# A change to a kernel

A Trainium2 kernel in Tile. Each change is traced through the code before it is run; then its result is given, and at the end why.

## The inputs

From the reference program:

~~~python
D_MODEL = 1024
BATCH = 1
SEQ = 2048
DEPTH = 1
DEC_BATCH = 1
DEC_SEQ = 64
PAST_LEN = 4096
CHUNK = 64
D_MIX = D_MODEL
D_DELTA = D_MIX // 2
D_POOL = D_MIX - D_DELTA
N_DHEADS = 4
HEAD_DIM = D_DELTA // N_DHEADS
D_QKV = 3 * D_DELTA
CONV_W = 4
POOL_WINDOWS = (2, 4, 8, 16)
N_POOL_GROUPS = len(POOL_WINDOWS)
POOL_GROUP = D_POOL // N_POOL_GROUPS
POOL_HIST = max(POOL_WINDOWS) - 1
D_IN = D_QKV + D_DELTA + 2 * N_DHEADS + D_POOL
D_FF = -(-8 * D_MODEL // (3 * 256)) * 256
EPS = 1e-6
kernel_name = "hybrid_gdn_pool_stream_step"
_drawn_inputs = setup_inputs
def setup_inputs(seed: int = 0) -> dict:
    key = jax.random.key(seed)
    ks = jax.random.split(key, 24)
    nrm = lambda k, shape, s: jax.random.normal(k, shape, jnp.float32) * s
    dt = jnp.exp(jax.random.uniform(ks[8], (DEPTH, N_DHEADS), jnp.float32, np.log(1e-3), np.log(0.1)))
    return {
        "x_prompt": nrm(ks[0], (BATCH, SEQ, D_MODEL), 1.0),
        "x_sample": nrm(ks[1], (DEC_BATCH, DEC_SEQ, D_MODEL), 1.0),
        "state_conv": nrm(ks[2], (DEPTH, DEC_BATCH, CONV_W - 1, D_QKV), 1.0),
        "state_delta": nrm(ks[3], (DEPTH, DEC_BATCH, N_DHEADS, HEAD_DIM, HEAD_DIM), 0.3),
        "state_pool": nrm(ks[4], (DEPTH, DEC_BATCH, POOL_HIST, D_POOL), 1.0),
        "norm1_w": 1.0 + nrm(ks[5], (DEPTH, D_MODEL), 0.05),
        "w_in": nrm(ks[6], (DEPTH, D_MODEL, D_IN), D_MODEL ** -0.5),
        "conv_w": nrm(ks[7], (DEPTH, CONV_W, D_QKV), CONV_W ** -0.5),
        "a_log": jnp.log(jax.random.uniform(ks[9], (DEPTH, N_DHEADS), jnp.float32, 1.0, 16.0)),
        "dt_bias": dt + jnp.log(-jnp.expm1(-dt)),
        "onorm_w": 1.0 + nrm(ks[10], (DEPTH, HEAD_DIM), 0.05),
        "pool_w": nrm(ks[11], (DEPTH, N_POOL_GROUPS, POOL_GROUP, POOL_GROUP), POOL_GROUP ** -0.5),
        "pool_scale": 1.0 + nrm(ks[12], (DEPTH, D_POOL), 0.1),
        "w_out": nrm(ks[13], (DEPTH, D_MIX, D_MODEL), D_MIX ** -0.5),
        "norm2_w": 1.0 + nrm(ks[14], (DEPTH, D_MODEL), 0.05),
        "w_gate": nrm(ks[15], (DEPTH, D_MODEL, D_FF), D_MODEL ** -0.5),
        "w_up": nrm(ks[16], (DEPTH, D_MODEL, D_FF), D_MODEL ** -0.5),
        "w_down": nrm(ks[17], (DEPTH, D_FF, D_MODEL), D_FF ** -0.5),
        "normf_w": 1.0 + nrm(ks[18], (D_MODEL,), 0.05),
    }
def setup_inputs(seed=0):
    import zlib
    import numpy as np
    out = dict(_drawn_inputs(seed))
    spreads = {}
    factors = {'onorm_w': 2.68}
    for name, (base, spread) in spreads.items():
        noise = np.random.default_rng([zlib.crc32(name.encode()), seed]).standard_normal(out[name].shape)
        drawn = base * np.exp(spread * noise) if base else spread * noise
        out[name] = __import__('jax').numpy.asarray(drawn.astype(out[name].dtype))
    for name, factor in factors.items():
        out[name] = (out[name] * factor).astype(out[name].dtype)
    return out
~~~

## The kernel

This version passes the check below. Parts that the changes do not touch are left out, as marked.

~~~python
import collections
import heapq
from contextlib import ExitStack
import concourse.bass as bass
import concourse.tile as tile
from concourse import mybir
from concourse._compat import with_exitstack
F16 = mybir.dt.float16
BF16 = mybir.dt.bfloat16
F32 = mybir.dt.float32
F32R = mybir.dt.float32r
AF = mybir.ActivationFunctionType
# ... lines 13 to 15 left out
P = 128
D = 1024
KT = D // P
SEQ = 2048
DEC = 64
NTOK = SEQ + DEC
C = 128
NF = 22
EPS = 1e-6
NH = 4
WIN = (2, 4, 8, 16)
HP = 15
PB = (512, 512, 512, 512)
NB = tuple(n + (DEC if j == 0 else 0) for j, n in enumerate(PB))
T0 = tuple(sum(NB[:j]) for j in range(len(NB)))
NBLK = len(PB)
MB = max(NB)
SO = PB[0] + 3
PSO = PB[0] + HP
# ... lines 35 to 38 left out
PX = PB[0] + 2 * HP + DEC
# ... lines 40 to 47 left out
class Machine:
# ... lines 49 to 51 left out
        self.nc, self.ops, self.seen, self.boost, self.n = nc, [], {}, 0, 0
# ... lines 53 to 56 left out
        self.wire = 0.0
# ... lines 58 to 61 left out
    def span(ap):
        size = mybir.dt.size(ap.dtype)
# ... lines 64 to 66 left out
        if ap.space == DRAM:
            W = t.shape[-1]
# ... lines 69 to 72 left out
        W = pat[0][0]
        row, lo = divmod(off, W)
# ... lines 75 to 81 left out
    def note(self, eng, name, args, kw):
# ... lines 83 to 87 left out
        first = "out" if "out" in kw else 0
# ... lines 89 to 110 left out
    def tile(self, name, tag, bufs, early, behind):
        self.tiles[name] = [tag, False, 0, 0.0, early]
        if behind:
            self.slots.setdefault(tag, [])
            self.later[tag] = bufs
        else:
            self.slots.setdefault(tag, [0.0] * bufs)
        self.queue.setdefault(tag, collections.deque()).append(name)
# ... lines 119 to 139 left out
        ps = any(x.space == PSUM for x in ins + [out])
# ... lines 141 to 248 left out
    def pick(self, ready, t):
        others = sorted(x for x in ready if x[2].kind != "r")
        if others:
            first = others[0]
            held = self.last == "r" and len(others) < len(ready) and t < min(x[2].ready + HOLD[x[0] >= 0] for x in others)
            if held:
                first = min(x for x in ready if x[2].kind == "r")
            ready.remove(first)
            heapq.heapify(ready)
            return first[2]
        return heapq.heappop(ready)[2]
    def run(self, op, t):
        op.start = t
        if op.eng == "tensor":
# ... lines 263 to 265 left out
            elif kind == "r":
                if op.ready <= free:
                    op.start = max(op.ready, free - (0.028 if self.last == "h" else 0.081))
                op.occ, op.lat = op.occ + 0.087, op.lat + 0.087
            elif self.last == "h":
                op.occ, op.lat = op.occ + 0.054, op.lat + 0.054
            else:
                op.occ, op.lat = op.occ + 0.02, op.lat + 0.02
            self.at, self.last = op.start, kind
# ... lines 275 to 281 stand in the diff
                other = "gpsimd" if op.eng == "vector" else "vector"
                more = min(max(self.busy[other] - t, 0.0), op.occ)
                op.occ, op.lat = op.occ + more, op.lat + more
                self.busy[op.eng] = t + op.occ
            self.free[op.eng] = t + op.occ
    def done(self, p, q):
        if p.eng == q.eng and p.eng != "sync":
            return p.start + (0.0 if p.eng == "tensor" else p.lat + self.OWN[p.eng] if id(p) in q.reads else p.occ)
# ... lines 290 to 292 left out
class Engine:
    def __init__(self, machine, eng):
        self.machine, self.eng = machine, eng
    def __getattr__(self, name):
        return lambda *args, **kw: self.machine.note(self.eng, name, args, kw)
class Pool:
    def __init__(self, machine, pool, early=False, behind=False):
        self.machine, self.pool, self.early, self.behind = machine, pool, early, behind
    def tile(self, shape, dtype, tag, name=None, bufs=1):
        t = self.pool.tile(shape, dtype, tag=tag, name=name, bufs=bufs)
        self.machine.tile(t.tensor.name, (id(self.pool), tag), bufs, self.early, self.behind)
        return t
@with_exitstack
def hybrid_kernel(ctx, tc, a, o):
    nc = machine = Machine(tc.nc)
    act = nc.scalar.activation
    tt = nc.vector.tensor_tensor
# ... lines 310 to 315 left out
    def mm(out, lhsT, rhs, start, stop, **kw):
        nc.tensor.matmul(out, lhsT, rhs, start=start, stop=stop, **kw)
        n = 1
        for d in out.shape[1:]:
            n *= d
        cost(n, rhs.dtype)
# ... lines 322 to 325 left out
        def __init__(self, gen, after=0.0, hot=False):
# ... lines 327 to 363 left out
    def pool(name, where=ctx, early=False, behind=False, **kw):
        return Pool(machine, where.enter_context(tc.tile_pool(name=name, bufs=1, **kw)), early, behind)
    cpool, wpool, opool = pool("cpool"), pool("wpool"), pool("opool")
# ... lines 367 to 371 left out
    cp1, gp = pool("cp1", p1, True), pool("gp", p1, True)
    x2d = dpool.tile([KT, P, NTOK], F32, tag="x2d", name="x2d")
    wpd = dpool.tile([KT, P, 512], F32, tag="wpd", name="wpd")
    od = dpool.tile([KT, P, PB[-2]], F32, tag="od", name="od")
    wsd = {"win": dpool.tile([21, 2, P, 1024], F32, tag="wnd", name="wnd"),
           "wout": dpool.tile([KT, 2, P, 1024], F32, tag="wod", name="wod")}
    gsd = {nm: dpool.tile([NF, P, 1024], F32, tag=f"g{nm}", name=f"g{nm}") for nm in KEEP}
    hpd = dpool.tile([NB2, 7, 4, P, N2], F32, tag="hpd", name="hpd")
    def psmm(name):
        if banks:
            banks.append(banks.pop(0))
        tag, n = banks[-1] if banks else ("mm", PSM)
        return psp.tile([P, 512], F32, tag=tag, name=name, bufs=n)
    psg = psmm
    def bank(i, name):
# ... lines 387 to 400 stand in the diff
    nc.vector.memset(onec, 1.0)
    qeps = cpool.tile([P, 1], F32, tag="qeps", name="qeps")
# ... lines 403 to 408 stand in the diff
        win = [("win", m) for m in range(21)]
        at = 5 + 4 * OUT_AFTER
        if j < NBLK - 1:
            plan += win[:at] + ([("wout", m) for m in range(KT)] if j else []) + win[at:]
        else:
            plan += win[:9] + win[17:] + win[9:17]
    plan += [("wout", m, i) for i in range(2) for m in range(KT)]
# ... lines 416 to 428 left out
    for op in order:
        if op[0] == "gu":
            plan.append(("gu", op[2]))
        else:
            plan += [("dn", m, *groups[op[2]]) for m in range(KT)] * len(halves(*op[1:])) if plain(*op[1:]) else [
                ("ds", m, *groups[op[2]]) for m in range(KT // 2)]
# ... lines 435 to 438 left out
    def wtiles(nm, second=False):
# ... lines 440 to 446 left out
    def prep():
        key = plan[state["at"]]
        state["at"] += 1
        if key in stored and key[0] != "gu":
            parts = []
            for i in range(2):
                t = wtiles(f"p{i}")[1]()
                nc.sync.dma_start(out=flat(t), in_=wsd[key[0]][key[1], i])
                parts.append(t)
        elif key[0] in ("win", "wout"):
            parts = []
            for i in range(2):
                raw, t = (f() for f in wtiles(f"p{i}"))
                src = a[key[0]][key[1]][:, 512 * i : 512 * i + 512]
                nc.sync.dma_start(out=raw, in_=wpd[key[1]] if key[0] == "wout" and i else src)
                if key == ("win", 0):
                    r3, h3, l3 = (x.rearrange("p (k c) -> p k c", c=P) for x in (raw, t[:, 0], t[:, 1]))
                    nc.gpsimd.memset(l3[:, :, 64:].bitcast(F32), 0.0)
                    nc.scalar.copy(l3[:, :, :64], r3[:, :, :64])
                    nc.scalar.copy(h3[:, :, :64], r3[:, :, :64])
                    tt(h3[:, :, 64:], r3[:, :, 64:], l3[:, :, :64].bitcast(F32), ALU.subtract)
                else:
                    wsplit(t, raw)
                parts.append(t)
            if len(key) == 2:
                due.append((key, [(wsd[key[0]][key[1], i], t) for i, t in enumerate(parts)]))
        elif key[0] == "dn":
            _, m, f0, G = key
            raw, parts = (f() for f in wtiles("d", m % 2 == 0))
            nc.sync.dma_start(out=raw[:, : G * P], in_=a["wd"][m][:, f0 * P : (f0 + G) * P])
            wsplit(parts, raw, G * P, nc.vector)
        elif key[0] == "ds":
            parts = prep_down(*key[1:])
        else:
            parts = prep_strassen(key)
        ready.append((key, parts))
        while due and due[0][0] != key:
            k, done = due.pop(0)
            for dst, t in done:
                nc.sync.dma_start(out=dst, in_=flat(t))
            stored.add(k)
# ... lines 488 to 503 left out
        for nm, src in (("11", "11"), ("S1", "21"), ("22", "22"), ("12", "12")):
            get(nm, src)
        for nm in ("S3", "S2", "S4"):
# ... lines 507 to 512 left out
        for i, nm in enumerate(FW):
# ... lines 514 to 517 left out
    def prep_down(m, f0, G):
# ... lines 519 to 530 left out
        for i, (nms, raw) in enumerate(((("11", "12"), top), (("S3", "S1"), s31), (("S2", "S4"), s24), (("22",), low[:, right]))):
            part = wtiles(f"d{nms[0]}", i % 2 == 1)[1]()
# ... lines 533 to 541 left out
    def weights(*key):
        weights_ahead()
        k, hl = ready.pop(0)
        assert k == key, (k, key)
        return hl
    def dense(ps, w, acts, lo, n, at=lambda k: (k // 4, k % 4), first=True, last=True):
# ... lines 548 to 555 left out
        ps = psg(nm)[:, :N2]
# ... lines 557 to 562 left out
    def split(dst, sl, src):
        nc.scalar.copy(dst[:, 0, sl], src)
        tt(dst[:, 1, sl], src, dst[:, 0, sl].bitcast(F32), ALU.subtract)
    class Block:
        def __init__(self, j):
# ... lines 568 to 570 left out
            self.kept = j == NBLK - 2
            self.nch = self.PB // C
            self.subs = S0 if self.dec else ((0, self.NB),)
            def segs(sample):
                if not self.dec:
                    return [(0, 0, self.PB, 0)]
                cut = S0[1][0]
                return [(0, 0, cut, 0), (1, 0, self.PB - cut, cut), (1, self.PB - cut, DEC, sample)]
            self.segs, self.psegs = segs(SO), segs(PSO)
            self.YW = SO + DEC if self.dec else self.PB
            self.PW = HP + (PSO + DEC if self.dec else self.PB)
    def stream_x(src, nm, t0, tag="xs"):
# ... lines 583 to 587 left out
    def rstd_pe(tag, r, src, subs, pool, ttag, tbufs):
        for lo, n in subs:
            rs = r[:, lo : lo + n]
            ps = psg(f"rp{tag}{lo}")
            for k in range(KT):
                sq = pool.tile([P, n], F32, tag=ttag, name=f"sq{k}{tag}{lo}", bufs=tbufs)
                act(sq[:, :n], src(k, lo, n), AF.Square)
                mm(ps[:, :n], ones, sq[:, :n], start=k == 0, stop=k == KT - 1)
# ... lines 596 to 601 stand in the diff
            for k in range(KT):
                x = src(k, lo, n)
                if k == 0:
                    act(rs, x, AF.Square)
                else:
                    sq = pool.tile([P, n], F32, tag=ttag, name=f"sq{k}{tag}{lo}", bufs=tbufs)
                    act(sq[:, :n], x, AF.Square)
                    eng.tensor_tensor(out=rs, in0=rs, in1=sq[:, :n], op=ALU.add)
# ... lines 610 to 616 stand in the diff
        nc.scalar.copy(four[:, :, 0, sl], src)
        tt(four[:, :, 1, sl], src, four[:, :, 0, sl].bitcast(F32), ALU.subtract)
    from_x0 = lambda k, lo, n: x0[k // 4][:, k % 4, lo : lo + n]
    def norm_stats(B):
        if B.j == 1:
            B.r = wpool.tile([P, 512], F32, tag="xc", name="rn1", bufs=XBUFS["xc"])
        else:
            B.r = cpool.tile([P, TB2], F32, tag="r", name=f"rn{B.j}")
        if B.j == 0:
            for _ in rstd_pe("n1_0", B.r, from_x0, S0, gp, "ext", 4):
                pass
        else:
            Chain(rstd(f"n1_{B.j}", B.r, stream_x(a["xT"], "xa", B.t0), [(0, B.NB)], gp, "ext", 4, nc.gpsimd))
    def norm_apply(B):
        hh = [bp.tile([P, 4, 2, MB], F32R, tag=f"h{i}", name=f"h{i}_{B.j}") for i in range(2)]
        B.h = [(k, hh[k // 4][:, k % 4]) for k in range(KT)]
        src = stream_x(a["xT"], "xb", B.t0)
        machine.boost = BOOST
        for lo, n in S0 if B.j == 0 else [(0, B.NB)]:
            sl = slice(lo, lo + n)
            for k in range(KT):
                w, h = n1w[:, k : k + 1], B.h[k][1]
                if B.j == 0:
                    t = from_x0(k, lo, n)
                    act(h[:, 0, sl], t, AF.Copy, scale=w)
                    stt(h[:, 1, sl], t, w, h[:, 0, sl].bitcast(F32), ALU.mult, ALU.subtract)
                else:
# ... lines 644 to 653 stand in the diff
            lo = B.subs[p][0] + b
            tt(dst, pp[p][:, b : b + n], B.r[:, lo : lo + n], ALU.mult)
        else:
            nc.scalar.copy(dst, pp[p][:, b : b + n])
    def project(B, *ms):
        ws = [weights("win", m) for m in ms]
        out = [[bank("ok"[i], f"pp{m}_{i}") if m == B.j == 0 else psmm(f"pp{B.j}_{m}_{lo}")
                for i, (lo, n) in enumerate(B.subs)] for m in ms]
        for ks in (range(4), range(4, KT)) if len(ms) > 1 else (range(KT),):
            for m, w, pss in zip(ms, ws, out):
# ... lines 664 to 667 left out
        return out if len(ms) > 1 else out[0]
    def one_k(B, m, w, ps, k, sl):
        t, c = B.h[k][1], slice(k % 4 * P, k % 4 * P + P)
        if m:
            for q, (wi, ai) in enumerate(((0, 0), (0, 1), (1, 0))):
                mm(ps, w[:, wi, c], t[:, ai, sl], start=k == 0 and q == 0, stop=k == KT - 1 and q == 2)
        else:
            cross = (ps, w[:, 1, c], t[:, 1, sl], False, False)
            both = (ps, w[:, 0, c], t[:, 0, sl], k == 0, k == KT - 1)
            for x in (both, cross) if k == 0 else (cross, both):
                mm(*x)
    B = Block(0)
# ... lines 680 to 685 left out
    for nm, w in CONSTS:
# ... lines 687 to 694 left out
    schist = names["sconv"].rearrange("p (m t) -> p m t", t=3)
    sphist = names["spool"].rearrange("p (m t) -> p m t", t=HP)
# ... lines 697 to 708 left out
    negm = cp1.tile([P, P], BF16, tag="negm", name="negm")
    nc.vector.tensor_copy(negm, lm_f[:, 7])
    negm2 = cp1.tile([P, P], BF16, tag="negm2", name="negm2")
    nc.vector.tensor_copy(negm2, lm_f[:, 7])
    nc.vector.memset(negm2[:DEC, DEC:], -1e30)
    id16 = cp1.tile([P, P], F16, tag="id16", name="id16")
    nc.vector.tensor_copy(id16, ident)
    idbf = cp1.tile([P, P], BF16, tag="idbf", name="idbf")
    nc.vector.tensor_copy(idbf, ident)
    chist = cp1.tile([P, 12, 3], F32, tag="chist", name="chist")
    nc.vector.memset(chist, 0.0)
    phist = cp1.tile([P, 4, HP], F32, tag="phist", name="phist")
    nc.vector.memset(phist, 0.0)
    Sp = cp1.tile([P, NH, P], F32, tag="Sp", name="Sp")
    nc.vector.memset(Sp, 0.0)
    def bc(t, nch, n):
        return t.unsqueeze(1).to_broadcast([t.shape[0], nch, n])
    fronts = []
    seqs = []
    class Front:
        def __init__(self, tag, B, h, Yqk, Yvz, c0):
            self.tag, self.B, self.h, self.Yqk, self.Yvz, self.c0 = tag, B, h, Yqk, Yvz, c0
            self.off = c0 * C
# ... lines 732 to 734 left out
        def ps(self, name):
            return bank(self.i % NLEV, name)
        def before(self, n, what):
            return lambda: self.i < n or getattr(fronts[self.i - n], what)
        def chunk(self, i, c):
            Y, r = (self.Yqk, i) if i < 2 else (self.Yvz, 0)
            return Y[:, r, self.off + c * C : self.off + (c + 1) * C]
        def e(self, t):
# ... lines 743 to 768 stand in the diff
            gt = lambda shape, dt, t, bufs, n="": gp.tile(shape, dt, tag=t, name=f"{t.split('_')[0]}{n}_{tag}", bufs=bufs)
            slot = self.i % NLEV
            lev = lambda dt, t, n="", shape=[P, 2, C], bufs=1: gt(shape, dt, f"{t}_{slot}", bufs, n)
            yield self.before(NOUT, "used")
            kn = self.kn = gt([P, 3, 2], F32, "kn", NOUT + 1)
            ktl = self.ktl = gt([P, 2, P], F32, "ktl", NOUT)
# ... lines 775 to 781 left out
            act(kn[:, 2], kn[:, 2], AF.Ln, bias=epsc)
            act(kn[:, 0], kn[:, 2], AF.Exp, scale=0.5)
            act(kn[:, 1], kn[:, 2], AF.Exp, scale=-1.0)
            tt(kn[:, 1], kn[:, 1], self.e(1), ALU.mult)
            ts(kn[:, 2], kn[:, 1], -1.0, None, ALU.mult)
# ... lines 787 to 793 stand in the diff
            n = DEC if self.h is None else C
# ... lines 795 to 806 stand in the diff
            ps = self.ps(f"gr_{tag}")
            for c in range(2):
                ck = slice(self.off + c * C, self.off + (c + 1) * C)
                mm(ps[:, c * 2 * C : (c + 1) * 2 * C], chunk(1, c), self.Yqk[:, :, ck], start=True, stop=True)
            v = ps.rearrange("p (c t n) -> p c t n", t=2, n=C)
            for c in range(2):
                stt(U[:, c], v[:, c, 1, :], kn[:, 1, c : c + 1], U[:, c], ALU.mult, ALU.mult)
            tt(Gam, v[:, :, 0, :], Gam, ALU.mult)
# ... lines 815 to 817 left out
            for l in range(nlev):
                Um = lev(F16, "Um", l, bufs=2)
                nc.gpsimd.tensor_tensor(out=Um, in0=U, in1=bc(lmask[:, l], 2, C), op=ALU.mult)
                new = TV32 if l == nlev - 1 else lev(F16, f"TV{l % 2}", l, [P, 2, 2, C])
                py = self.ps(f"py{l}_{tag}")
                for c in range(2):
                    mm(py[:, c * C : (c + 1) * C], Um[:, c], id16 if l == 0 else TV[:, 0, c], start=True, stop=True)
                if l == 0:
                    idb = bc(id16, 2, C)
                    tt(new[:, 0], idb, two(py), ALU.subtract)
                    nc.gpsimd.tensor_tensor(out=new[:, 1], in0=idb, in1=Um, op=ALU.subtract)
                else:
                    Yt = lev(F16, "Yt", l)
                    nc.scalar.copy(Yt, two(py))
                    yield LAT_A
                    pt = self.ps(f"pt{l}_{tag}")
                    for c in range(2):
                        mm(pt[:, c * C : (c + 1) * C], TV[:, 1, c], Yt[:, c], start=True, stop=True)
                    for c in range(2):
                        mm(pt[:, (c + 2) * C : (c + 3) * C], Yt[:, c], TV[:, 1, c], start=True, stop=True)
                    tt(new, TV, pt.rearrange("p (t c n) -> p t c n", t=2, n=C), ALU.subtract)
# ... lines 839 to 844 left out
            for c in range(2):
                mm(pf[:, c * C : (c + 1) * C], U[:, c], T[:, c], start=True, stop=True)
            tt(F, F, two(pf), ALU.subtract)
            yield LAT_F
            px = self.ps(f"px0_{tag}")
            for c in range(2):
                mm(px[:, c * C : (c + 1) * C], F[:, c], V[:, c], start=True, stop=True)
            tt(T, V, two(px), ALU.add)
            yield LAT_D
            yield self.before(NX, "used")
            X = self.X = gt([P, 2, C], F32, "X", NX)
            px = self.ps(f"px1_{tag}")
            for c in range(2):
                mm(px[:, c * C : (c + 1) * C], F[:, c], T[:, c], start=True, stop=True)
            tt(X, V, two(px), ALU.add)
            self.levels = True
            ptr2 = self.ps(f"ptv_{tag}")
            vtk = self.vtk = gt([P, 2, P], F32, "vtk", NX)
# ... lines 863 to 868 left out
    class Head:
        def __init__(self, tag, B, h, Yqk, Yvz):
            self.tag, self.B, self.h, self.Yqk, self.Yvz = tag, B, h, Yqk, Yvz
            self.prior, self.done = seqs[-1] if seqs else None, False
            seqs.append(self)
            self.f = [Front(f"{tag}{i}", B, h, Yqk, Yvz, 2 * i) for i in range(1 if h is None else 2)]
            for i, f in enumerate(self.f):
                Chain(f.all(), LAT_SILU + 0.5 * i, True)
            Chain(self.all(), LAT_SILU, True)
        def norm(self, W, po, qsq):
            osq = gp.tile([P, 512], F32, tag="osq", name=f"osq_{self.tag}", bufs=2)
            act(osq[:, :W], po[:, :W], AF.Square)
# ... lines 881 to 887 stand in the diff
            nc.gpsimd.tensor_tensor(out=osq[:, :W], in0=osq[:, :W], in1=self.Yvz[:, 1, :W], op=ALU.mult)
            return osq
        def squares(self, W):
            qsq = gp.tile([P, 512], F32, tag="osq", name=f"qsq_{self.tag}", bufs=2)
            act(qsq[:, :W], self.Yqk[:, 0, :W], AF.Square, scale=P * EPS**0.5)
            return qsq
        def all(self):
            yield lambda: (self.prior is None or self.prior.done) and self.f[0].done
            yield from self.sample() if self.h is None else self.prompt()
            self.done = True
        def prompt(self):
# ... lines 899 to 902 left out
            for f in self.f:
                yield lambda: f.done
                for c in range(2):
                    pk = bank("k", f"pk{c}_{f.tag}")
                    mm(pk[:, :P], f.chunk(1, c), S, start=True, stop=True)
                    rhs = gp.tile([P, P], F32, tag="rhs", name=f"rhs{c}_{f.tag}", bufs=2)
                    stt(rhs, pk[:, :P], f.e(0)[:, c : c + 1], f.vtk[:, c, :], ALU.mult, ALU.subtract)
                    yield LAT_D
                    mm(pk[:, P : 2 * P], f.X[:, c], rhs, start=True, stop=True)
                    vn = gp.tile([P, P], F32, tag="vn", name=f"vn{c}_{f.tag}", bufs=2)
                    act(vn, pk[:, P : 2 * P], AF.Copy, scale=f.kn[:, 2, c : c + 1])
                    yield LAT_D
                    osl = slice((f.c0 + c) * C, (f.c0 + c + 1) * C)
                    mm(pk[:, 2 * P : 3 * P], f.ktl[:, c, :], vn, start=True, stop=True)
                    mm(po[:, osl], S, f.Qd[:, c, :], start=True, stop=False)
                    mm(po[:, osl], vn, f.QKG[:, c], start=False, stop=True)
# ... lines 919 to 921 left out
            osq = yield from self.norm(512, po, qsq)
# ... lines 923 to 927 left out
        def sample(self):
# ... lines 929 to 932 left out
            vnm = gp.tile([P, PX], F32, tag="ext", name=f"vnm_{tag}", bufs=4)[:, :512].rearrange(
                "p (c i n) -> p c i n", i=2, n=P)
# ... lines 935 to 958 left out
            osq = yield from self.norm(2 * C, po, qsq)
            split4(self.B.o4, slice(PB[0], MB), osq[:, : 2 * C].rearrange("p (h n) -> p h n", n=DEC))
    def rows(B, pab):
# ... lines 962 to 984 left out
        for lo, n in chunks:
            nc.vector.tensor_tensor_scan(Rt[0:4, lo : lo + n], ones[0:4, :n], Rt[0:4, lo : lo + n], 0.0,
                                         ALU.mult, ALU.add)
        for c, (lo, n) in enumerate(chunks):
# ... lines 989 to 994 left out
        for c, (lo, n) in enumerate(chunks):
            mm(pc[:n, c * 12 : c * 12 + 12], Rt[:, lo : lo + n], sel12, start=True, stop=True)
        act(EC[:, :nch, :], pc[:, : 12 * nch].rearrange("p (c t) -> p c t", t=12), AF.Exp)
        if B.dec:
            ECs = B.ECs = cp1.tile([P, 3, 2], F32, tag="ECs", name="ECs")
            for i in range(2):
                t = slice(i * DEC, (i + 1) * DEC)
                act(ECs[t], pc[t, 12 * nch : 12 * nch + 12].rearrange("p (t c i) -> p t c i", t=3, i=2)[:, :, :, i], AF.Exp)
            YW += DEC
        nc.vector.tensor_copy(Ghl[0:32, :YW], Rt[0:32, :YW])
        tt(Ghl[32:64, :YW], Rt[0:32, :YW], Ghl[0:32, :YW].bitcast(F32), ALU.subtract)
    stash = [wpool.tile([P, 512], F32, tag="xc", name=f"st{i}", bufs=XBUFS["xc"]).rearrange("p (i n) -> p i n", i=2) for i in range(2)]
    def silu(Yt, nm):
        E = gp.tile([P, SO + P], F32, tag="w2", name=f"E{nm}", bufs=2)[:, : Yt.shape[1]]
        act(E, Yt, AF.Exp, scale=-1.0)
        act(E, E, AF.Ln, bias=onec)
        act(E, E, AF.Exp, scale=-1.0)
        tt(Yt, Yt, E, ALU.mult)
    def head_project(B, h, first=None):
        j = B.j
        if len(heads) >= NY:
            drain(lambda: heads[-NY].done)
        Yqk = gp.tile([P, 2, 512], F32, tag="Yqk", name=f"Yqk{j}_{h}", bufs=NY)
        Yvz = gp.tile([P, 2, 512], F32, tag="Yvz", name=f"Yvz{j}_{h}", bufs=NY)
        Yi = [Yqk[:, 0], Yqk[:, 1], Yvz[:, 0], Yvz[:, 1]]
        hs = slice(h * DEC, (h + 1) * DEC)
        Si = [stash[i // 2][:, i % 2, hs] for i in range(4)]
        for i in range(3):
            m = 4 * i + h
            ext = gp.tile([P, PX], F32, tag="ext", name=f"ext{j}_{m}", bufs=4)
            nc.gpsimd.tensor_copy(ext[:, 0:3], chist[:, m, :])
            if B.dec:
                nc.gpsimd.tensor_copy(ext[:, SO : SO + 3], schist[:, m, :])
            pp = first if first and i == 0 else project(B, 1 + 4 * h + i)
            for p, b, n, dst in B.segs:
# ... lines 1030 to 1036 stand in the diff
                    stt(y, ext[:, lo + t : lo + t + n], convw[:, m, t : t + 1], y, ALU.mult, ALU.add)
        pp = project(B, 4 + 4 * h)
        for p, b, n, dst in B.segs:
            evict(B, Yi[3][:, dst : dst + n] if dst < B.PB else Si[3], pp, p, b, n)
        for i, Yt in enumerate(Yi):
            silu(Yt, f"{i}_{j}_{h}")
        out = [Head(f"p{j}_{h}_", B, h, Yqk, Yvz)]
        if B.dec and h == NH - 1:
# ... lines 1045 to 1048 left out
    def pool_group(B, g, pp):
        j, PW, win = B.j, B.PW, WIN[g]
        pe = gp.tile([P, PX], F32, tag="ext", name=f"pe{j}_{g}", bufs=4)
        nc.gpsimd.tensor_copy(pe[:, 0:HP], phist[:, g, :])
        if B.dec:
            nc.gpsimd.tensor_copy(pe[:, PSO : PSO + HP], sphist[:, g, :])
        for p, b, n, dst in B.psegs:
# ... lines 1056 to 1062 stand in the diff
            lo = 2 * step - 1
            nc.gpsimd.tensor_tensor(out=nx[:, lo:PW], in0=cur[:, lo:PW], in1=cur[:, lo - step : PW - step],
                                    op=ALU.add)
            cur, step = nx, 2 * step
        dd = gp.tile([P, PX], F32, tag="pw", name=f"pd{j}_{g}", bufs=2)
        stt(dd[:, HP:PW], cur[:, HP:PW], 1.0 / win, pe[:, HP:PW], ALU.mult, ALU.subtract)
        if j == 0:
            tt(dd[:, HP : HP + 16], cur[:, HP : HP + 16], pcnt[:, g, :], ALU.mult)
            tt(dd[:, HP : HP + 16], dd[:, HP : HP + 16], pe[:, HP : HP + 16], ALU.subtract)
        yield 8.0
        if B.kept:
            nc.sync.dma_start(out=od[4 + g], in_=dd[:, HP:PW])
            return
        yield lambda: B.o is not None
        for s0, sn, dst in [(0, B.PB, 0)] + ([(B.PB, DEC, PSO)] if B.dec else []):
            split(B.o[4 + g], slice(s0, s0 + sn), dd[:, HP + dst : HP + dst + sn])
    def fold_pool():
        for g in range(4):
            ts(poolw[:, g, :], poolw[:, g, :], psc[:, g : g + 1], None, ALU.mult)
            for i in range(2):
# ... lines 1083 to 1088 left out
                mm(ps, poolw[:, g, :], t, start=True, stop=True)
                nc.scalar.copy(t, ps)
                nc.sync.dma_start(out=wpd[sl, :, g * P : (g + 1) * P].rearrange("m p c -> p m c"), in_=t3)
                yield LAT_APPLY
    def new_o(B, pool=None, tag="op", bufs=2):
        four = [(pool or opool).tile([P, 4, 2, MB], F32R, tag=tag or f"h{k}", name=f"op{k}_{B.j}", bufs=bufs) for k in range(2)]
        B.o, B.o4 = [four[k // 4][:, k % 4] for k in range(KT)], four[0]
    def pools(B):
        for gs in ((0,), (1,), (2,), (3,)) if B.dec else ((0,), (1,), (2, 3)):
            pps = project(B, *(17 + g for g in gs))
            for g, pp in zip(gs, pps if len(gs) > 1 else (pps,)):
# ... lines 1100 to 1113 stand in the diff
                    tt(x, ps[:, :n], x, ALU.add)
                    nc.sync.dma_start(out=x2d[m, :, B.t0 + lo : B.t0 + lo + n], in_=x)
    def stats2(b, pool, tag, tbufs):
        r = cpool.tile([P, TB2], F32, tag="r", name=f"r{b}")
        src = stream_x(x2d, f"xd{b}_", TB2 * b)
        yield from rstd(f"n2_{b}", r, src, SUBS2, pool, tag, tbufs, nc.gpsimd)
# ... lines 1120 to 1129 left out
        for k in range(4):
# ... lines 1131 to 1133 left out
            gt(out=t3, in0=b22, in1=b12, op=ALU.subtract)
# ... lines 1135 to 1138 left out
            gt(out=b12, in0=b12, in1=b11, op=ALU.subtract)
# ... lines 1140 to 1143 left out
            gt(out=t2, in0=b22, in1=b12, op=ALU.subtract)
# ... lines 1145 to 1155 left out
    for j in range(NBLK):
        first = None
        if j:
            pab, first = project(B, 0, 1)
        else:
            pab = project(B, 0)
        machine.boost = HOT_ROWS
        rows(B, pab)
        machine.boost = 0
        blocks.append(B)
        nxt = Block(j + 1) if j + 1 < NBLK else None
        B.heads, B.pools = [], []
# ... lines 1168 to 1187 left out
        if nxt is not None:
            pools(B)
            norm_apply(nxt)
        prev, B = B, (nxt if nxt is not None else B)
    hq = {}
    def load_h(b, names):
        for nm in names:
            for k in range(4):
# ... lines 1196 to 1201 left out
                nc.scalar.copy(t[:, 0], raw)
                (nc.gpsimd if b and k in HPOOL else nc.vector).tensor_tensor(
                    out=t[:, 1], in0=raw, in1=t[:, 0].bitcast(F32), op=ALU.subtract)
# ... lines 1205 to 1208 left out
    machine.boost = BOOST
# ... lines 1210 to 1213 left out
    machine.boost = 0
    out_proj(last_prev)
    stats0.wait()
    hA = [bp.tile([P, 6, 2, N2], F32R, tag=f"h{i}", name=f"hA{i}") for i in range(2)]
    for i in range(12):
        hq.setdefault(FH[i // 4], []).append(hA[i // 6][:, i % 6])
    Chain(load_h(0, FH[:3]))
# ... lines 1221 to 1227 stand in the diff
    p1.close()
    f2 = pool("f2", behind=True)
    wq["pool"] = f2
    banks += [("mm", PSM), ("bk", 1), ("mm", PSM), ("bo", 1), ("mm", PSM)] + [(f"b{i}", 1) for i in range(NLEV)]
    for nm in FH[3:]:
# ... lines 1233 to 1236 left out
    def new_y(b):
        ys = [f2.tile([P, 2, N2], F32, tag=f"y{m}", name=f"y{m}_{b}") for m in range(KT)]
# ... lines 1239 to 1241 left out
    def final_norm(b, ys):
        for i in range(2):
            rf = cpool.tile([P, TB2], F32, tag="r", name=f"rf{b}_{i}")
            src = lambda k, *_: ys[k][:, i]
            yield from rstd(f"nf{b}_{i}_", rf, src, [(0, N2)], f2, "t", TB, nc.gpsimd)
            for k in range(KT):
# ... lines 1248 to 1251 left out
        lo = b * TB2 + i * N2
        stt(y, y, nfw[:, k : k + 1], rf[:, :N2], ALU.mult, ALU.mult)
        nc.sync.dma_start(out=o["yT"][k, :, lo : lo + N2], in_=y)
    def last_norm(b, ys, i, done):
        rf = tmp(f"rf{b}_{i}")
        for k in range(KT):
# ... lines 1258 to 1265 left out
        ps = psg(f"rpnf{b}_{i}")[:, :N2]
        mm(ps, ones, rf, start=True, stop=False)
        mm(ps, ones, sq, start=False, stop=True)
        act(rf, ps, AF.Ln, bias=epsc, scale=1.0 / D)
        act(rf, rf, AF.Exp, scale=-0.5)
# ... lines 1271 to 1277 left out
        machine.boost = HURRY
        what(*args)
        machine.boost = 0
    def by_half(n):
        return [(k, wi, 0) for k in range(n) for wi in (0, 1)] + [(k, 0, 1) for k in range(n)]
    def gate_up(b, f):
# ... lines 1284 to 1286 left out
        def add(ps, nw, nh, first=False):
            for n, (i, wi, ai) in enumerate(by_half(4)):
                mm(ps, w[nw][:, wi, i * P : (i + 1) * P], hq[nh][i][:, ai, :], start=first and n == 0, stop=n == 11,
                   skip_group_check=not first)
# ... lines 1291 to 1337 left out
    def factors(b, f, u, v):
# ... lines 1339 to 1341 left out
        def split(nm, x):
            hi, lo = t[nm]
# ... lines 1344 to 1347 left out
        for nm, x in (("11", u[:, 0]), ("21", v[:, 0]), ("22", v[:, 1])):
# ... lines 1349 to 1353 left out
        for nm, x in (("T1", u[:, 1]), ("T2", t2), ("T3", t3), ("T4", t4)):
            split(nm, x)
        return t
    def down_strassen(b, gi, hs, ys):
        f0, G = groups[gi]
        for m in range(KT // 2):
            w = weights("ds", m, f0, G)
            x, y, z = (psmm(f"d{i}{b}_{gi}_{m}")[:, :N2] for i in "xyz")
            for ps, nw, nh, j, i in ((x, "11", "11", 0, 0), (y, "S1", "T1", 1, 1), (z, "12", "21", 0, 0), (x, "S2", "T2", 0, 1),
                                     (y, "S4", "22", 0, 1), (x, "S3", "T3", 1, 1), (x, "22", "T4", 1, 0)):
                first = nw in ("11", "S1", "12")
# ... lines 1365 to 1381 left out
    for op in order:
        b = op[1]
        if op[0] == "gu":
# ... lines 1385 to 1390 left out
            if b in SDOWN:
                gi = max(g for g, (f0, G) in enumerate(groups) if f0 <= f)
                if plain(b, gi):
                    if f == groups[gi][0] or f == groups[gi][0] + 2:
                        two = opool.tile([P, 2, 2, TB2], F32R, tag="op", name=f"h3l{f}", bufs=2)
                    for i in range(2):
                        split(two[:, f % 2], slice(i * N2, (i + 1) * N2), h3[f][:, i])
                    h3[f] = two[:, f % 2]
# ... lines 1399 to 1413 left out
                    Chain(last_norm(b, ys[b], *which, done))
                down(b, op[2], hs, ys[b], which, done)
            if op[2] == len(groups) - 1 and b + 1 < NB2:
                nxt = Chain(between(b))
# ... lines 1418 to 1429 stand in the diff
LAT_F = 1.2
LAT_TV = 2.0
LAT_G = 4.53
LAT_SILU = 7.08
LAT_STAT = 1.63
LAT_APPLY = 1.69
# ... lines 1436 to 1442 stand in the diff
WAIT_STAT = 8.46
CONSTS = (("ident", 128), ("convw", 48), ("onw", 1), ("psc", 4), ("pcnt", 64), ("poolw", 512), ("sgn", 1),
          ("dtb", 1), ("alog", 1), ("sel12", 12), ("sel", 4), ("sconv", 36), ("spool", 60), ("sdelta", 512))
def _layout(inp):
# ... lines 1447 to 1452 left out
    r["xT"] = xa.T.reshape(KT, P, NTOK)
# ... lines 1454 to 1464 left out
    for h in range(NH):
# ... lines 1466 to 1541 left out
~~~

## The check

Each version is built for the chip and then run in the instruction-level simulator with its race detector on. The run must end, and the outputs must be finite and agree with the reference within bounds. A version can fail by a data race, a semaphore race, a deadlock, NaN or inf, wrong values, a read of memory that it has not written, or a refusal by the build. The simulator fills memory that was never written with NaN and refuses most reads of bytes that still belong to an earlier tile. Tile gives a tile its slot at its first write; tiles of one tag take their slots in the order in which the code first writes them, while other ready work may be reordered; a deadlock over slots is found when the kernel is built.

## Change 1, to the kernel above

~~~diff
--- before.py
+++ after.py
@@ -275,7 +275,7 @@
             self.free["tensor"] = op.start + op.occ
         elif op.eng == "sync":
             self.free["sync"] = t + op.occ
-            self.wire = max(self.wire, t + op.occ) + op.size / (400e3 if op.size > 300000 else 320e3)
+            self.wire = max(self.wire, t + op.occ) + op.size / (320e3 if op.size < 300000 else 400e3)
             op.lat = self.wire + 1.35 - t
         else:
             if op.port:
@@ -387,14 +387,15 @@
         return psp.tile([P, 512], F32, tag=f"b{i}", name=name, bufs=1)
     x0 = [opool.tile([P, 4, NB[0]], F32, tag="op", name=f"x0_{i}", bufs=2) for i in range(2)]
     S0 = (0, NB[0] // 2), (NB[0] // 2, NB[0] // 2)
-    for lo, n in S0:
-        for i in range(2):
-            nc.sync.dma_start(out=x0[i][:, :, lo : lo + n],
-                              in_=a["xT"][4 * i : 4 * i + 4, :, lo : lo + n].rearrange("k p t -> p k t"))
     CW = a["consts"].shape[1]
     consts = cp1.tile([P, CW], F32, tag="consts", name="consts")
     ones = cpool.tile([P, P], F32, tag="ones", name="ones")
     nc.vector.memset(ones, 1.0)
+    idle = psmm("idle")
+    for i in range(WARM):
+        mm(idle[:, :P], ones, ones, start=True, stop=True)
+    onesr = cpool.tile([P, P], F32R, tag="onesr", name="onesr")
+    nc.vector.tensor_copy(onesr, ones)
     epsc = cpool.tile([P, 1], F32, tag="epsc", name="epsc")
     nc.vector.memset(epsc, EPS)
     onec = cpool.tile([P, 1], F32, tag="onec", name="onec")
@@ -403,6 +404,10 @@
     nc.vector.memset(qeps, P * EPS * EPS)
     nw = cpool.tile([P, 3 * KT], F32, tag="nw", name="nw")
     nc.sync.dma_start(out=nw, in_=a["nw"])
+    for lo, n in S0:
+        for i in range(0, KT, 2):
+            nc.sync.dma_start(out=x0[i // 4][:, i % 4 : i % 4 + 2, lo : lo + n],
+                              in_=a["xT"][i : i + 2, :, lo : lo + n].rearrange("k p t -> p k t"))
     n1w, n2w, nfw = (nw[:, i * KT : (i + 1) * KT] for i in range(3))
     plan = []
     for j in range(NBLK):
@@ -596,6 +601,11 @@
             act(rs, ps[:, :n], AF.Ln, bias=epsc, scale=1.0 / D)
             act(rs, rs, AF.Exp, scale=-0.5)
             yield (lo, n)
+    def colsum(ps, x, hi, lo):
+        nc.scalar.copy(hi, x)
+        tt(lo, x, hi.bitcast(F32), ALU.subtract)
+        mm(ps, onesr, hi, start=True, stop=False)
+        mm(ps, onesr, lo, start=False, stop=True)
     def rstd(tag, r, src, subs, pool, ttag, tbufs, eng):
         for lo, n in subs:
             rs = r[:, lo : lo + n]
@@ -610,7 +620,7 @@
                 yield LAT_STAT
             yield WAIT_STAT
             ps = psg(f"rp{tag}{lo}")
-            mm(ps[:, :n], ones, rs, start=True, stop=True)
+            colsum(ps[:, :n], rs, *(pool.tile([P, n], F32R, tag=ttag, name=f"{i}{tag}{lo}", bufs=tbufs) for i in ("hi", "lo")))
             act(rs, ps[:, :n], AF.Ln, bias=epsc, scale=1.0 / D)
             act(rs, rs, AF.Exp, scale=-0.5)
     def split4(four, sl, src):
@@ -644,10 +654,10 @@
                     t = src(k, lo, n)
                     stt(t, t, w, B.r[:, sl], ALU.mult, ALU.mult)
                     split(h, sl, t)
-            if B.j == lo == 0:
-                machine.boost = 2 * BOOST
-                prep()
-                machine.boost = BOOST
+                if B.j == lo == 0 and k == 1:
+                    machine.boost = 2 * BOOST
+                    prep()
+                    machine.boost = BOOST
         machine.boost = 0
     def evict(B, dst, pp, p, b, n):
         if B.j == 0:
@@ -743,26 +753,26 @@
             if self.h is None:
                 return self.B.ECs[:, t]
             return self.B.EC[:, self.c0 : self.c0 + 2, 4 * t + self.h]
-        def rowmm(self, ps, start):
+        def rowmm(self, ps):
             G = self.B.Ghl
             if self.h is None:
                 for h in range(NH):
                     mm(ps[:, h * DEC : (h + 1) * DEC], selp[:, h, :].to_broadcast([P, P]), G[:, SO : SO + DEC],
-                       start=start, stop=start or h == NH - 1)
+                       start=True, stop=True)
             else:
                 mm(ps[:, : 2 * C], selp[:, self.h, :].to_broadcast([P, P]), G[:, self.off : self.off + 2 * C],
-                   start=start, stop=True)
+                   start=True, stop=True)
         def negmm(self, ps):
             G = self.B.Ghl
             if self.h is None:
                 for h in range(NH):
                     mm(ps[:, h * DEC : (h + 1) * DEC], G[:, SO : SO + P], seln[:, h, :].to_broadcast([P, DEC]),
-                       start=False, stop=False)
+                       start=False, stop=h == NH - 1, skip_group_check=True)
             else:
                 for c in range(2):
                     at = self.off + c * C
                     mm(ps[:, c * C : (c + 1) * C], G[:, at : at + C], seln[:, self.h, :].to_broadcast([P, C]),
-                       start=False, stop=False)
+                       start=False, stop=c == 1, skip_group_check=True)
         def all(self):
             tag, chunk = self.tag, self.chunk
             two = lambda ps: ps[:, : 2 * C].rearrange("p (c n) -> p c n", n=C)
@@ -787,7 +797,7 @@
             yield self.before(NLEV, "levels")
             TV32 = lev(F32, "TV32", "", [P, 2, 2, C])
             gb = self.ps(f"gb_{tag}")
-            self.rowmm(gb, True)
+            self.rowmm(gb)
             EG = TV32[:, 0]
             act(EG, two(gb), AF.Exp)
             EL = self.EL = gt([P, NH if self.h is None else 2, 1], F32, "EL", NOUT)
@@ -795,12 +805,11 @@
             nc.gpsimd.tensor_copy(EL, EG.rearrange("p c n -> p (c n)").rearrange("p (e n) -> p e n", n=n)[:, :, n - 1 : n])
             Qd = self.Qd = gt([P, 2, C], F32, "Qd", NOUT)
             tt(Qd, self.Yqk[:, 0, self.off : self.off + 2 * C].rearrange("p (c n) -> p c n", n=C), EG, ALU.mult)
-            dd = self.ps(f"dd_{tag}")
-            mm(dd[:, : 2 * C], idbf, bc(negm2 if self.h is None else negm, 2, C), start=True, stop=False)
-            self.negmm(dd)
-            self.rowmm(dd, False)
+            mm(gb[:, : 2 * C], idbf, bc(negm2 if self.h is None else negm, 2, C), start=False, stop=False,
+               skip_group_check=True)
+            self.negmm(gb)
             Gam = self.QKG = gt([P, 2, C], F32, "Gam", NOUT)
-            act(Gam, two(dd), AF.Exp)
+            act(Gam, two(gb), AF.Exp)
             U = lev(F32, "Gst")
             nc.gpsimd.tensor_tensor(out=U, in0=Gam, in1=bc(ident, 2, C), op=ALU.subtract)
             yield LAT_G
@@ -881,7 +890,10 @@
             tt(osq[:, :W], osq[:, :W], qsq[:, :W], ALU.add)
             yield LAT_A
             ps = bank("k", f"os_{self.tag}")
-            mm(ps[:, :W], ones, osq[:, :W], start=True, stop=True)
+            if seqs[-1] is self and self.B.j == NBLK - 1:
+                mm(ps[:, :W], ones, osq[:, :W], start=True, stop=True)
+            else:
+                colsum(ps[:, :W], osq[:, :W], *(gp.tile([P, 512], F32R, tag="osh", name=f"os{i}_{self.tag}", bufs=2)[:, :W] for i in "hl"))
             act(osq[:, :W], ps[:, :W], AF.Ln, bias=qeps, scale=1.0 / P)
             act(osq[:, :W], osq[:, :W], AF.Exp, scale=-0.5)
             stt(osq[:, :W], po[:, :W], onw, osq[:, :W], ALU.mult, ALU.mult)
@@ -1030,7 +1042,7 @@
                 evict(B, ext[:, 3 + dst : 3 + dst + n], pp, p, b, n)
             nc.gpsimd.tensor_copy(chist[:, m, :], ext[:, B.PB : B.PB + 3])
             if B.dec:
-                nc.sync.dma_start(out=o["csamp"][m], in_=ext[:, SO + DEC : SO + DEC + 3])
+                nc.gpsimd.tensor_copy(schist[:, m, :], ext[:, SO + DEC : SO + DEC + 3])
             for y, lo, n in [(Yi[i], 0, B.PB)] + ([(Si[i], SO, DEC)] if B.dec else []):
                 act(y, ext[:, lo : lo + n], AF.Copy, scale=convw[:, m, 0:1])
                 for t in range(1, 4):
@@ -1056,7 +1068,7 @@
             evict(B, pe[:, HP + dst : HP + dst + n], pp, p, b, n)
         nc.gpsimd.tensor_copy(phist[:, g, :], pe[:, B.PB : B.PB + HP])
         if B.dec:
-            nc.sync.dma_start(out=o["psamp"][g], in_=pe[:, PSO + DEC : PSO + DEC + HP])
+            nc.gpsimd.tensor_copy(sphist[:, g, :], pe[:, PSO + DEC : PSO + DEC + HP])
         cur, step = pe, 1
         while step < win:
             nx = gp.tile([P, PX], F32, tag="pw", name=f"pw{j}_{g}_{step}", bufs=2)
@@ -1100,14 +1112,15 @@
                 B.pools.append(Chain(pool_group(B, g, pp)))
     def out_proj(B):
         acts = [(k, B.o[k]) for k in (4, 5, 6, 7, 0, 1, 2, 3)]
+        first = 4 if B.kept else KT - 1
         late = [B.j - NBLK + 2] if B.j >= NBLK - 2 else []
         src = stream_x(a["xT"], "xc", B.t0, "xc")
-        for ms in ((0, 1), *((m,) for m in range(2, KT))) if B.kept else ((m,) for m in range(KT)):
+        for ms in ((0, 1), *((m,) for m in range(2, KT))) if B.kept or B.j == NBLK - 1 else ((m,) for m in range(KT)):
             ws = [weights("wout", m, *late) for m in ms]
             for lo, n in B.subs:
                 xs = [src(m, lo, n) for m in ms]
                 pss = [psmm(f"pz{B.j}_{m}_{lo}") for m in ms]
-                for part in (acts[:4], acts[4:]) if len(ms) > 1 else (acts,):
+                for part in (acts[:first], acts[first:]) if len(ms) > 1 else (acts,):
                     for w, ps in zip(ws, pss):
                         dense(ps, w, part, lo, n, first=part[0] is acts[0], last=part[-1] is acts[-1])
                 for m, x, ps in zip(ms, xs, pss):
@@ -1221,7 +1234,7 @@
     drain(lambda: all(g.done for g in B.heads) and all(c.done for c in B.pools))
     out_proj(B)
     drain()
-    for nm, t in (("cprompt", chist), ("pprompt", phist)):
+    for nm, t in (("cprompt", chist), ("pprompt", phist), ("csamp", schist), ("psamp", sphist)):
         nc.sync.dma_start(out=o[nm].rearrange("m p t -> p m t"), in_=t)
     for nm, t in (("dprompt", Sp), ("dsamp", Ss)):
         nc.sync.dma_start(out=o[nm].rearrange("h k v -> k h v"), in_=t)
@@ -1418,12 +1431,13 @@
     drain()
     machine.issue()
 AHEAD = 3
+WARM = 12
 PSM = 3
 BOOST = 100000
 HOLD = 0.4, 3.0
 BACKLOG, IDLE, AHEAD_OPS = 4.0, 0.0, 400
 MARGIN = {"tensor": 0.25, "vector": 0.1, "scalar": 0.1, "gpsimd": 0.1, "sync": 2.0}
-NY, NLEV, NOUT, NX = 3, 3, 5, 3
+NY, NLEV, NOUT, NX = 3, 3, 3, 3
 XBUFS = {"xs": 4, "xc": 3}
 LAT_A = 1.5
 LAT_D = 1.5
@@ -1436,7 +1450,7 @@
 TB = 7
 LATER = 1
 HURRY = 400
-KEEP = ("S1", "S2", "S3", "S4")
+KEEP = ("11", "S1", "S2", "12", "S3", "S4", "22")
 HOT_ROWS = BOOST
 HPOOL = (0, 1, 2, 3)
 LAT_LOAD = 0.6
~~~

### Trace

1. Hunks in order.
   - `self.wire`: a rate in the scheduling estimate.
   - The x0 loads move after `nw` and become four two-plane DMAs per half. `idle` (one PSUM tile, 12 matmuls) and `onesr` (F32R, 512 B per partition) are new.
   - `colsum` is new, a high/low split with two F32R matmuls. `rstd` calls it with two tiles of `ttag`, and `Head.norm` with two tiles of the new tag `osh`.
   - `prep()` moves inside the k loop at k == 1.
   - `rowmm` always uses start=True, stop=True. `negmm` gains new stop flags and `skip_group_check`. Bank `dd` disappears, and the decay exponent is now accumulated in `gb`.
   - csamp and psamp go through `schist` and `sphist` to DMAs at the end.
   - `out_proj` pairs m = 0, 1 for the last block too, and the part boundary changes.
   - Constants: WARM = 12, NOUT 5 to 3, a longer KEEP.

2. The rate is the same except at exactly 300000 bytes, and it feeds only the estimate. For x0, i = 0, 2, 4, 6 gives tiles 0, 0, 1, 1 and planes 0:2, 2:4, 0:2, 2:4. Two column halves of 288 cover NB[0] = 576, so every byte is loaded once.

3. `idle`: `ones` is set by memset before the matmuls, the output is 128 fp32 columns in one bank, and nothing reads it. `WARM` is a module name assigned before the kernel is called. `onesr` is written by a tensor_copy before any `colsum`.

4. `colsum`: is the sum preserved? `hi` is the rounded x and `lo` is x − hi. The first matmul starts over the full [:, :n], and the second adds on the same columns, whose bits the first has just set. The `ext` slots are 606 × 4 B and the new tiles at most 512 × 4 B. The tiles are made hi then lo and written in that order. Names carry the tag and lo, so they differ. Whether two more `ext` requests can block among four slots depends on chain code that is only partly printed.

5. Space: `osh` adds 2 × 2048 = 4096 B. NOUT 5 to 3 removes two each of `ktl`, `Qd` and `Gam` (1024 B each), 6144 B, besides small `kn` and `EL` slots. The pool shrinks. `before(NOUT, "used")` uses the same constant as the slots; heads consume fronts in creation order, so front i waits only on front i−3.

6. `prep()` at k == 1 with j == 0, lo == 0 runs once, as before, so the plan position is unchanged.

7. The gb merge, prompt case (h = 0..3). `rowmm` does one matmul on gb[:, :256] with start=True. Bits of columns 0..255 are set and the data is the row term R. `act(EG, two(gb), AF.Exp)` reads it. Then the `idbf` matmul with start=False adds the mask, and `negmm` adds −G on 0:128 and 128:256. The result is R + mask − G, as `dd` held before. The write after the read in one bank is ordered by the tile dependencies. This case is sound.

8. The gb merge, sample case (self.h is None, block 0, h == NH − 1). Are all four column groups still marked written when the mask matmul arrives? `rowmm` runs:
   - h = 0: columns 0:64, start=True. Bits of the bank are cleared, then 0:64 set.
   - h = 1: columns 64:128, start=True. The bank is cleared again, and only 64:128 is set.
   - h = 2: only 128:192 set.
   - h = 3: only 192:256 set.

   The Trainium skill's PSUM page states that a first matmul clears the written bits over the whole 2 KiB bank on the quadrants it writes, not just over its own columns, and leaves the data alone. EG therefore still reads four correct groups.

9. Next, `mm(gb[:, : 2 * C], idbf, bc(negm2...), start=False, ...)` covers columns 0:256. Columns 192:256 have the bit set and add. Columns 0:192 have it clear, so the mask overwrites R. `negmm` then adds −G_j per head, now with bits set. Heads 0, 1 and 2 end as mask − G_j, with the row term lost. The old code started `dd` once with a 256-column mask matmul and added the rows with start=False, so it avoided this. `skip_group_check=True` only silences the group check. No later line restores R.

10. Magnitude. `EG` is exp of the row term and is the decay, so G is a non-positive running sum over 64 tokens and −G_j is positive. Where the mask is 0, Gam becomes exp(−G_j) instead of exp(G_i − G_j) ≤ 1. With a_log from uniform 1..16 and dt from 1e-3 to 0.1, a typical head sums to roughly 9 by token 63, and stronger heads to tens. Gam then reaches about e^9 or beyond.

11. This goes into `stt(U[:, c], v[:, c, 1, :], kn[:, 1, ...], U[:, c], ...)` and then into the level inversion, where `Um`, `Yt` and the earlier `TV` tiles are F16 with a maximum of 65504. With off-diagonal entries from about ten to above a thousand, the inverse of a 32-row unit triangular block is a product over many such steps and passes 65504 quickly. An F16 write then becomes inf, and the following matmuls multiply inf by zeros outside the triangle, giving NaN. Three heads are affected, and one moderately strong decay among them is enough. If all were very weak, the result would be finite but wrong.

12. Histories: `schist[:, m]` is copied into ext[:, SO:SO+3] before the new copy writes it from ext[:, SO+DEC : SO+DEC+3], both on gpsimd, and Tile tracks the overlap. `sphist` is alike. Both are stored before `p1.close()`, and their views have the prompt histories' shapes.

13. `out_proj`, last block: `weights` is taken in order m = 0, 1, then 2..7, the same keys. Parts are acts[:7] and acts[7:], with first and last flagged by identity. The pair takes two banks of PSM = 3, as the kept block does. KEEP adds three DRAM tiles. Its consuming lines are left out.

14. Weighing: the lost row term in the sample front is certain on every schedule, since TensorE writes in program order. It is met in block 0. No build refusal or race is visible before it. The forecast is that decay factors above one overflow the F16 inversion, so inf or NaN appears, with plainly wrong finite values as the alternative.

Verdict before the run: it produces NaN or inf (chance of passing: 5 in 100).

### Result

The version produced NaN or inf.

~~~text
NonfiniteError: Um0_s0_817 has 5 nonfinite elements, 0.0152587890625%
~~~

## Trying a fix

Steps 8 and 9 found the fault. Um0_s0 is the sample front's first F16 product; its 5 nonfinite elements are 5 of 32768, the printed 0.0152587890625%. The overflow comes before the inversion. The repair must keep all four heads' written bits, so rowmm may start once only.

~~~diff
--- before.py
+++ after.py
@@ -759,5 +759,5 @@
                 for h in range(NH):
                     mm(ps[:, h * DEC : (h + 1) * DEC], selp[:, h, :].to_broadcast([P, P]), G[:, SO : SO + DEC],
-                       start=True, stop=True)
+                       start=h == 0, stop=True, skip_group_check=h > 0)
             else:
                 mm(ps[:, : 2 * C], selp[:, self.h, :].to_broadcast([P, P]), G[:, self.off : self.off + 2 * C],
~~~

Head 0 clears the bank's bits; heads 1 to 3 find theirs clear, overwrite and set them. The mask and negmm then add on all 256 columns. No space changes. The skip flag is the one the change uses for its other added matmuls, and the written bits are still followed. The remaining risk is an objection to these column groups, or a fault in the later histories, out_proj or KEEP paths that the first failure hid. Chance of passing: 85 in 100.

The patched version passed the check.

The pass confirms that keeping the four row terms in `gb` cures the fault, not tested on a chip. The merge stays whole; only the group check on heads 1 to 3 is given up. "The repair must", "may start once only" is too strong: the old four starts were sound because the sum was built in `dd`, a later tile of the same one-slot bank tag, which opened with its own start over all 256 columns and added the rows without a start. "The overflow comes before the inversion" holds for the nonfinite values; an F16 overflow is not shown. That `s0` means the sample front rests on a left-out line.

## Why change 1 failed

The deciding rule is on the Trainium skill's PSUM page: a start clears the written bits of the whole 2 KiB bank on the quadrants written, and keeps the data. The older kernel also had four starts on `gb` but only read it afterwards; it accumulated in `dd`, with one start over 256 columns. By the same rule a chip would be harmed too, with no error raised (not run).

The trace in hindsight. The forecast was right, by the right cause. Steps 8 and 9 decided it. Step 1 is wrong to say that a bank disappears: `dd` was a second tile on the bank tag that `gb` uses, and only that tile goes.

The recount agrees with the trace: 4096 B for `osh`, 6144 B freed, 288-column halves, acts[:7]. Step 11 put the main weight on the inversion passing 65504; the message shows nonfinite values earlier, in `Um` at level 0, before any level matmul, though the step did list `Um` among the F16 tiles. Its entry sizes were estimates, and step 10 rested on decay lines that are left out.

The failing run settles that the values reach nonfinite rather than merely wrong. The trace named no second fault, and the patched version showed none.

To carry over. When a PSUM tile that was only read after several `start=True` matmuls on separate columns becomes an accumulation target, trace the written bits of the whole bank in each quadrant written: where the starts cover the same quadrants, only the last started columns still add. `skip_group_check=True` does not change that.
